# A change to a kernel

A Trainium2 kernel in Tile. Each change is traced through the code before it is run; then its result is given, and at the end why.

## The inputs

From the reference program:

~~~python
D_MODEL = 1024
BATCH = 1
SEQ = 512
DEPTH = 2
CHUNK = 64
Q_BLOCK = 128
N_MIXERS = 2
ATTN_HEADS = 8
ATTN_HEAD_DIM = 64
ATTN_WIDTH = ATTN_HEADS * 2 * ATTN_HEAD_DIM
ROPE_DIM = ATTN_HEAD_DIM // 4
ROPE_THETA = 500000.0
CONV_WIDTH = 3
CONV_CH = D_MODEL
D_FF = -(-8 * D_MODEL // (3 * 256)) * 256
ALPHA = (2 * DEPTH) ** 0.25
BETA = (8 * DEPTH) ** -0.25
N_ATTN_LAYERS = (DEPTH + 1) // 2
N_CONV_LAYERS = DEPTH // 2
LN_EPS = 1e-5
NEG_INF = -1e30
DEPTH_2 = 1
N_HEADS_ATTN = 8
N_KV_HEADS = 2
HEAD_DIM_ATTN = 64
ATTN_GROUP = N_HEADS_ATTN // N_KV_HEADS
WINDOW = 128
ATTN_BLOCK = WINDOW
N_REL_BUCKETS = 32
REL_MAX_DISTANCE = 128
N_HEADS_MLSTM = 4
HEAD_DIM_MLSTM = 128
MLSTM_CHUNK = 64
CONV_WIDTH_2 = 5
ATTN_Q_W = N_HEADS_ATTN * HEAD_DIM_ATTN
ATTN_KV_W = N_KV_HEADS * HEAD_DIM_ATTN
MLSTM_W = N_HEADS_MLSTM * HEAD_DIM_MLSTM
MLSTM_GATE_W = 2 * 2 * N_HEADS_MLSTM
MERGE_W = 2 * D_MODEL
D_IN_PROJ = sum(IN_SPLITS)
N_GROUPS = 4
EXPERTS_PER_GROUP = 8
TOP_K_EXPERT = 2
def setup_inputs(seed=0):
    out = dict(first_inputs(seed))
    for name, value in second_inputs(seed + 1).items():
        if name != "x":
            out[name + "_2"] = value
    return out
def setup_inputs(seed=0):
    import zlib
    import numpy as np
    out = dict(_drawn_inputs(seed))
    spreads = {}
    factors = {'attn_lambda_q2': 5.712,
     'attn_subln_g': 2.909,
     'norm1_g_2': 3.376,
     'attn_q_gain_2': 6.664,
     'attn_k_gain_2': 7.375,
     'attn_sink_2': 8.0,
     'mlstm_conv_b_2': 18.733,
     'mlstm_out_gain_2': 4.933,
     'merge_b_2': 7.072,
     'norm2_g_2': 2.704,
     'b_router_group_2': 3.343,
     'b_router_expert_2': 3.149}
    for name, (base, spread) in spreads.items():
        noise = np.random.default_rng([zlib.crc32(name.encode()), seed]).standard_normal(out[name].shape)
        drawn = base * np.exp(spread * noise) if base else spread * noise
        out[name] = __import__('jax').numpy.asarray(drawn.astype(out[name].dtype))
    for name, factor in factors.items():
        out[name] = (out[name] * factor).astype(out[name].dtype)
    return out
~~~

## The kernel

This version passes the check below. Parts that the changes do not touch are left out, as marked.

~~~python
import math
from contextlib import ExitStack
from itertools import chain, islice
import concourse.bass as bass
import concourse.tile as tile
from concourse import mybir
from concourse._compat import with_exitstack
F32 = mybir.dt.float32
F32R = mybir.dt.float32r
BF16 = mybir.dt.bfloat16
I32 = mybir.dt.int32
U32 = mybir.dt.uint32
# ... lines 13 to 18 left out
P = 128
T = 512
NT = T // P
D = 1024
KD = D // P
# ... lines 24 to 33 left out
def blocks_kernel(ctx: ExitStack, tc: tile.TileContext, a, out):
# ... lines 35 to 41 left out
    psum = ctx.enter_context(tc.tile_pool(name="psum", bufs=4, space=PSUM))
# ... lines 43 to 45 left out
    ring = dense.enter_context(tc.tile_pool(name="ring", bufs=2))
    def pbank(tag, name="pb"):
        return psum.tile([P, T], F32, tag=tag, name=name)
    def split(hi, lo, src):
        act.activation(hi, src, AF.Copy)
        dve.tensor_tensor(out=lo, in0=src, in1=hi.bitcast(F32), op=ALU.subtract)
    class Weights:
        def __init__(self):
            self.plan, self.raw, self.parts, self.n = [], {}, {}, 0
        def add(self, src, kt, cols, gain=None):
            self.plan.append((src, kt, cols, gain))
        def load(self, i):
            if i < len(self.plan) and i not in self.raw:
                src, kt, cols, gain = self.plan[i]
                raw = ring.tile([P, kt, cols], F32, tag="raw", name="raw")
                if callable(src):
                    src(raw)
                else:
                    for k0, k1 in ((0, kt // 2), (kt // 2, kt)) if i == 0 else ((0, kt),):
                        nc.sync.dma_start(raw[:, k0:k1], src[k0 * P:k1 * P].rearrange("(k p) c -> p k c", p=P))
                if gain is not None:
                    nc.gpsimd.tensor_tensor(out=raw, in0=raw, in1=gain().unsqueeze(2).to_broadcast([P, kt, cols]),
                                            op=ALU.mult)
                self.raw[i] = raw
        def prepare(self, i):
            if i < len(self.plan) and i not in self.parts:
                self.load(i)
# ... lines 73 to 76 left out
                for k0, k1 in ((0, hk), (hk, kt))[:kt]:
                    split(hi[:, k0:k1], lo[:, k0:k1], self.raw[i][:, k0:k1])
                self.parts[i] = (hi, lo)
        def get(self):
            i = self.n
            self.n += 1
            self.prepare(i)
            self.load(i + 1)
            self.prepare(i + 1)
            self.load(i + 2)
            return self.parts.pop(i)
    W = Weights()
    def weave(*streams):
        live = [[0, n, g] for g, n in streams]
        while live:
            e = min(live, key=lambda e: e[0] / e[1])
            e[0] += 1
            if next(e[2], live) is live:
                live.remove(e)
    def run(gen):
        for _ in gen:
            pass
    def mm3(ps, ah, al, bh, bl, start, stop):
        pe.matmul(ps, al, bh, start=start, stop=False)
        pe.matmul(ps, ah, bl, start=False, stop=False)
        pe.matmul(ps, ah, bh, start=False, stop=stop)
# ... lines 103 to 129 left out
    def to_T_half(xt, src, t, g):
        ps = psum.tile([P, 4, P], F32, tag="m", name="tp")
        for j in range(4):
            pe.transpose(ps[:, j, :], src[:, j * P:(j + 1) * P], ident)
        split(xt[0][:, 4 * g:4 * g + 4, t * P:(t + 1) * P],
              xt[1][:, 4 * g:4 * g + 4, t * P:(t + 1) * P], ps)
    def to_T(xt, src, t):
        for g in range(2):
            to_T_half(xt, src[:, g * 512:(g + 1) * 512], t, g)
    VEC = {}
    vecs = const.tile([P, P], F32, tag="vecs", name="vecs")
    def load_vectors(pool):
# ... lines 142 to 154 left out
        act.activation(vecs, vps, AF.Copy)
# ... lines 156 to 160 left out
    def make_bias(pool):
# ... lines 162 to 166 left out
        ps = pbank("m", "bps")
        pe.matmul(ps[0:8], tab, oh, start=True, stop=True)
        sb = pool.tile([8, T], F32, tag="pr1", name="sb")
        act.activation(sb, ps[0:8], AF.Copy)
        nc.gpsimd.dma_start(bias_dram, sb)
    class Norm:
        def __init__(self, g, b):
            self.g = lnp.tile([P, D], F32, tag="g", name="g")
            self.b = lnp.tile([P, D], F32, tag="b", name="b")
            nc.gpsimd.dma_start(self.g, bcast_rows(g, D))
            nc.gpsimd.dma_start(self.b, bcast_rows(b, D))
            self.sums = small.tile([P, NT, 2], F32, tag="lns", name="lns", bufs=2)
        def residual(self, t, half, ps):
            sl = X[:, t, half * 512:(half + 1) * 512]
            dve.scalar_tensor_tensor(out=sl, in0=sl, scalar=ALPHA, in1=ps, op0=ALU.mult, op1=ALU.add,
                                     accum_out=self.sums[:, t, half:half + 1])
            self.scr = ps
        def tile(self, t):
            x, s = X[:, t, :], self.sums[:, t]
            nm = small.tile([P, 2], F32, tag="lnm", name="lnm")
            for i, c in enumerate((HALF_MEAN, 1.0)):
                dve.tensor_scalar(out=nm[:, i:i + 1], in0=s[:, 0:1], scalar1=s[:, 1:2], scalar2=-c / D,
                                  op0=ALU.add, op1=ALU.mult)
            ss = small.tile([P, 2], F32, tag="nss", name="nss")
            for hh in range(2):
                act.activation(self.scr, x[:, hh * 512:(hh + 1) * 512], AF.Square, scale=HALF_MEAN,
                               bias=nm[:, 0:1], accum_out=ss[:, hh:hh + 1])
            dve.scalar_tensor_tensor(out=x, in0=x, scalar=nm[:, 1:2], in1=self.g, op0=ALU.add, op1=ALU.mult)
            rs = rms_scale(ss, LN_EPS)
            dve.scalar_tensor_tensor(out=x, in0=x, scalar=rs, in1=self.b, op0=ALU.mult, op1=ALU.add)
    HALF_MEAN = (0.5 / D) ** 0.5
    def rms_half(t, hh, ss, scr):
        act.activation(scr, X[:, t, hh * 512:(hh + 1) * 512], AF.Square, scale=HALF_MEAN,
                       accum_out=ss[:, hh:hh + 1])
    def rms_scale(ss, eps):
        h = small.tile([P, 1], F32, tag="ns1", name="ns1")
        dve.tensor_scalar(out=h, in0=ss[:, 0:1], scalar1=ss[:, 1:2], scalar2=0.5 * eps,
                          op0=ALU.add, op1=ALU.add)
        rs = small.tile([P, 1], F32, tag="nrs", name="nrs")
        newton(rs, h, 1)
        return rs
    def out_parts(nk):
        parts = [(k, min(4, nk - k)) for k in range(0, nk, 4)]
        return parts, (parts if len(parts) == 2 else [parts[-1]] + parts[:-1])
    def plan_out(w, nk, first=None):
        for half, pp in enumerate(out_parts(nk)):
            for k0, kt in (first if half == 0 and first else pp):
                W.add(w[k0 * P:(k0 + kt) * P, half * 512:(half + 1) * 512], kt, 512)
    def out_half0(kh, kl, nk, fin, first=None):
        banks = [None] * NT
        seen = 0
        for k0, kt in first or out_parts(nk)[0]:
            wh, wl = W.get()
            for t in range(NT):
                if banks[t] is None:
                    banks[t] = pbank("g", "po")
                for k in range(kt):
                    mm3(banks[t], kh[:, k0 + k, t * P:(t + 1) * P], kl[:, k0 + k, t * P:(t + 1) * P],
                        wh[:, k, :], wl[:, k, :], seen + k == 0, seen + k == nk - 1)
                if seen + kt == nk:
                    fin(t, 0, banks[t])
                yield
            seen += kt
    def out_half1(kh, kl, nk, fin, done):
        pp = out_parts(nk)[1]
        banks = [None] * NT
        seen = 0
        for k0, kt in pp[:-2]:
            wh, wl = W.get()
            for t in range(NT):
                if banks[t] is None:
                    banks[t] = pbank("g", "po")
                for k in range(kt):
                    mm3(banks[t], kh[:, k0 + k, t * P:(t + 1) * P], kl[:, k0 + k, t * P:(t + 1) * P],
                        wh[:, k, :], wl[:, k, :], seen + k == 0, False)
                yield
            seen += kt
        ws = [(k0, kt) + W.get() for k0, kt in pp[-2:]]
        for t in range(NT):
            if banks[t] is None:
                banks[t] = pbank("g", "po")
            s = seen
            for k0, kt, wh, wl in ws:
                for k in range(kt):
                    mm3(banks[t], kh[:, k0 + k, t * P:(t + 1) * P], kl[:, k0 + k, t * P:(t + 1) * P],
                        wh[:, k, :], wl[:, k, :], s == 0, s == nk - 1)
                    s += 1
# ... lines 254 to 259 stand in the diff
            for evac, (wh, wl) in zip(evacs, ws):
                ps = psum.tile([P, 256], F32, tag="g", name="pq")
                for k in range(KD):
                    mm3(ps, xt[0][:, k, t * P:(t + 1) * P], xt[1][:, k, t * P:(t + 1) * P],
                        wh[:, k, :], wl[:, k, :], k == 0, k == KD - 1)
                evac(t, ps)
                yield
# ... lines 267 to 284 stand in the diff
        load_xt(t)
    with tc.tile_pool(name="att", bufs=2, side="right", reuse_waits="tile") as ap_, \
            tc.tile_pool(name="att1", bufs=1, side="right", reuse_waits="tile") as a1:
        V = a1.tile([P, NT, D], F32, tag="V", name="V")
        oT = (a1.tile([P, KD, T], F32R, tag="oh", name="oh"), a1.tile([P, KD, T], F32R, tag="ol", name="ol"))
        plan_out(a["attn_w_o"][0], KD, WO_FIRST)
        def rotary(x):
            v = x.rearrange("p t (c e) -> p t c e", e=64)
            x1, x2 = v[:, :, :, 0:8], v[:, :, :, 8:16]
            cc = rope[:, 0].unsqueeze(2).to_broadcast([P, NT, 4, 8])
            ss = rope[:, 1].unsqueeze(2).to_broadcast([P, NT, 4, 8])
            tmp = ap_.tile([P, 4, NT * 4, 8], F32, tag="pr1", name="rt")
            tmp = [tmp[:, i].rearrange("p (t c) e -> p t c e", c=4) for i in range(4)]
            for o, i0, i1 in ((0, x1, cc), (1, x2, ss), (2, x2, cc), (3, x1, ss)):
                dve.tensor_tensor(out=tmp[o], in0=i0, in1=i1, op=ALU.mult)
# ... lines 300 to 313 stand in the diff
                pe.transpose(ps[:, t * P:(t + 1) * P], qk[n, h // 2][:, t, h % 2 * P:(h % 2 + 1) * P], ident)
            return ps
        def head_start(h):
            kT = ap_.tile([P, 2, T], F32R, tag="kT", name="kT")
            qT = ap_.tile([P, 2, 2, T], F32R, tag="qT", name="qT")
            up, down = slice(0, 64), slice(64, P)
            ps = head_turned("k", h)
            for c, rows in enumerate((up, down)):
                split(kT[up, c], kT[down, c], ps[rows])
            ps = head_turned("q", h)
            for c, rows in enumerate((up, down)):
                split(qT[up, c, 0], qT[down, c, 0], ps[rows])
                split(qT[down, c, 1], qT[up, c, 1], ps[rows])
            return dict(kT=kT, qT=qT, o=ap_.tile([P, NT, P], F32, tag="o", name="o"),
                        ss=ap_.tile([P, NT], F32, tag="ss", name="ss"))
        def head_scores(u):
            t, qT, kT = u["t"], u["qT"], u["kT"]
            nk = (t + 1) * P
            mx = small.tile([P, 2], F32, tag="mx", name="mx")
            sm = small.tile([P, 2], F32, tag="sm", name="sm")
            S = []
            for c in range(2):
                s = pbank("m", "sc")
                for i in (1, 0):
                    pe.matmul(s[:, :nk], qT[:, c, i, t * P:(t + 1) * P], kT[:, c, :nk], start=i == 1, stop=i == 0)
                dve.memset(s[0:64, nk - 64:nk], NEG)
                dve.reduce_max(out=mx[:, c:c + 1], in_=s[:, :nk], axis=AX.X)
                S.append(s)
            dve.tensor_scalar(out=mx, in0=mx, scalar1=-0.125, scalar2=None, op0=ALU.mult)
            pr = [ap_.tile([P, T], F32, tag=f"pr{c}", name="pr") for c in range(2)]
            for c in range(2):
                act.activation(pr[c][:, :nk], S[c][:, :nk], AF.Exp, bias=mx[:, c:c + 1], scale=0.125,
                               accum_out=sm[:, c:c + 1])
            rc = small.tile([P, 2], F32, tag="rc", name="rc")
            dve.reciprocal(rc, sm)
            cf = small.tile([P, 1], F32, tag="cf", name="cf")
            dve.scalar_tensor_tensor(out=cf, in0=sm[:, 0:1], scalar=nlam, in1=rc[:, 1:2],
                                     op0=ALU.mult, op1=ALU.mult)
            dve.scalar_tensor_tensor(out=pr[0][:, :nk], in0=pr[1][:, :nk], scalar=cf,
                                     in1=pr[0][:, :nk], op0=ALU.mult, op1=ALU.add)
            u["pr"], u["rc"] = pr[0], rc
        def head_turn(u):
            pr, t = u["pr"], u["t"]
            nk = (t + 1) * P
            pt = pbank("m", "pta")
            for b in range(t + 1):
                pe.transpose(pt[:, b * P:(b + 1) * P], pr[:, b * P:(b + 1) * P], ident)
            u["aT"] = ap_.tile([P, T], F32, tag="aT", name="aT", bufs=1)
            act.activation(u["aT"][:, :nk], pt[:, :nk], AF.Copy)
        def head_values(u):
            h, t, rc, o, ss, aT = (u[n] for n in ("h", "t", "rc", "o", "ss", "aT"))
            po = pbank("m", "pov")
            for b in range(t + 1):
                pe.matmul(po[:, :P], aT[:, b * P:(b + 1) * P], V[:, b, h * P:(h + 1) * P],
                          start=b == 0, stop=b == t)
            act.activation(o[:, t, :], po[:, :P], AF.Copy, scale=rc[:, 0:1])
            act.activation(po[:, P:2 * P], po[:, :P], AF.Square, scale=rc[:, 0:1], accum_out=ss[:, t:t + 1])
        def head_norm(u, t0, t1):
            o, ss = u["o"], u["ss"]
            rs = small.tile([P, NT], F32, tag="rs4", name="rs4")
            rsqrt(rs[:, t0:t1], ss[:, t0:t1], t1 - t0, LN_EPS, 1.0 / P)
            for t in range(t0, t1):
                dve.tensor_scalar(out=o[:, t, :], in0=o[:, t, :], scalar1=rs[:, t:t + 1], scalar2=None,
                                  op0=ALU.mult)
        def head_out(u, t0, t1):
            h, o, sl = u["h"], u["o"], slice(t0 * P, t1 * P)
            pt = pbank("m", "pto")
            for t in range(t0, t1):
                pe.transpose(pt[:, t * P:(t + 1) * P], o[:, t, :], ident)
            act.activation(oT[0][:, h, sl], pt[:, sl], AF.Copy, scale=gsub)
            dve.scalar_tensor_tensor(out=oT[1][:, h, sl], in0=pt[:, sl], scalar=gsub,
                                     in1=oT[0][:, h, sl].bitcast(F32), op0=ALU.mult, op1=ALU.subtract)
        def attend():
            units = [dict(h=h, t=t) for h in range(8) for t in range(NT)]
            n = len(units)
            heads = {0: head_start(0)}
            ends = {i: (0, NT) for i in range(NT - 1, n - 1, NT)} | {n - 2: (0, NT - 1), n - 1: (NT - 1, NT)}
            for i in range(n + 2):
                if i < n:
                    u = units[i]
                    h = u["h"]
                    u.update(heads[h])
                    head_scores(u)
                    if u["t"] == 2 and h + 1 < 8:
                        heads[h + 1] = head_start(h + 1)
                    yield
                if i > 1:
                    head_values(units[i - 2])
                    if i - 2 in ends:
                        head_norm(units[i - 2], *ends[i - 2])
                    yield
                if 0 < i <= n:
                    head_turn(units[i - 1])
                    yield
                if i - 3 in ends:
                    head_out(units[i - 3], *ends[i - 3])
            yield
            head_out(units[n - 1], *ends[n - 1])
        norm0 = Norm(a["ln1_g"][0], a["ln1_b"][0])
        gsub = a1.tile([P, 1], F32, tag="gsub", name="gsub")
        nc.sync.dma_start(gsub, a["attn_subln_g"].rearrange("a b -> b a"))
        rope = a1.tile([P, 2, NT, 8], F32, tag="rope", name="rope")
        nc.sync.dma_start(rope, a["c_rope"].rearrange("(t p) c e -> p c t e", p=P))
# ... lines 417 to 429 stand in the diff
        lam2 = a1.tile([P, 2], F32, tag="lam2", name="lam2")
        dve.reduce_sum(out=lam2, in_=lp, axis=AX.X)
        act.activation(lam2, lam2, AF.Exp)
        nlam = a1.tile([P, 1], F32, tag="nlam", name="nlam")
# ... lines 434 to 444 stand in the diff
        run(att)
        run(fill)
        xt = new_xt()
        def done0(t, xt=xt):
            norm0.tile(t)
            to_T(xt, X[:, t, :], t)
        run(out_half1(oT[0], oT[1], KD, norm0.residual, done0))
    def plan_cols(w, c0, n=256, gain=None):
        W.add(w[:, c0:c0 + n], KD, n, gain)
    def proj_T(xt, evac, nk=KD):
        wh, wl = W.get()
        for f in range(2):
            ps = pbank("g", "pT")
            for k in range(nk):
                mm3(ps, wh[:, k, f * P:(f + 1) * P], wl[:, k, f * P:(f + 1) * P],
                    xt[0][:, k], xt[1][:, k], k == 0, k == nk - 1)
            evac(f, ps)
            yield
    def proj_T_first(xt, *evacs):
        ws = [W.get() for _ in evacs]
        ps = [[pbank("g", "pT") for _ in range(2)] for _ in evacs]
        for h0, h1 in ((0, 256), (256, 512)):
            for c, (wh, wl) in enumerate(ws):
                for f in range(2):
                    for k in range(KD):
                        mm3(ps[c][f][:, h0:h1], wh[:, k, f * P:(f + 1) * P], wl[:, k, f * P:(f + 1) * P],
                            xt[0][:, k, h0:h1], xt[1][:, k, h0:h1], k == 0, k == KD - 1)
                    if h1 == 512:
                        evacs[c](f, ps[c][f])
    def plan_ffn(l):
        for c in range(KF // 2):
            plan_cols(a["ffn_w_gate"][l], 256 * c)
            plan_cols(a["ffn_w_up"][l], 256 * c)
        plan_out(a["ffn_w_down"][l], KF)
    def swiglu(l, xt, norm, done, prep=None):
        with tc.tile_pool(name="ffn", bufs=1, side="right", reuse_waits="tile") as fp, \
                tc.tile_pool(name="ffw", bufs=2, side="right", reuse_waits="tile") as fw:
            hh = fp.tile([P, KF, T], F32R, tag="hh", name="hh")
            hl = fp.tile([P, KF, T], F32R, tag="hl", name="hl")
            for c in range(KF // 2):
                sg = [fw.tile([P, T], F32, tag=f"sg{f}", name="sg", bufs=1) for f in range(2)]
                def gate(f, ps):
                    act.activation(sg[f], ps, AF.Silu)
                def up(f, ps):
                    dve.tensor_tensor(out=sg[f], in0=sg[f], in1=ps, op=ALU.mult)
                    split(hh[:, 2 * c + f, :], hl[:, 2 * c + f, :], sg[f])
                if c == 0:
                    proj_T_first(xt, gate, up)
                else:
                    run(proj_T(xt, gate))
                    run(proj_T(xt, up))
            if prep is not None:
                prep(fw)
            run(out_half0(hh, hl, KF, norm.residual))
            run(out_half1(hh, hl, KF, norm.residual, done))
    plan_ffn(0)
    norm1 = Norm(a["ln2_g"][0], a["ln2_b"][0])
    xn = new_xt()
    def done1(t, xt=xn):
        norm1.tile(t)
        to_T(xt, X[:, t, :], t)
    for c in range(4):
        for g in (1, 2, 0):
            plan_cols(a["conv_w_in"][0], 1024 * g + 256 * c)
    plan_out(a["conv_w_out"][0], KD)
    swiglu(0, xt, norm1, done1)
    xt = xn
    with tc.tile_pool(name="cnv", bufs=1, side="right", reuse_waits="tile") as cp, \
            tc.tile_pool(name="cnw", bufs=2, side="right", reuse_waits="tile") as cw:
        yT = (cp.tile([P, KD, T], F32R, tag="yh", name="yh"), cp.tile([P, KD, T], F32R, tag="yl", name="yl"))
        u = [cp.tile([P, T + 2], F32, tag=f"u{i}", name="u") for i in range(4)]
        for i in range(4):
            dve.memset(u[i][:, 0:2], 0.0)
        for c in range(4):
            cg = [cw.tile([P, T], F32, tag=f"cg{f}", name="cg") for f in range(2)]
            yy = [cw.tile([P, T], F32, tag=f"yy{f}", name="yy") for f in range(2)]
            def cgate(f, ps):
                act.activation(cg[f], ps, AF.Copy)
            def conv(f, ps):
                ch, uu, y = 2 * c + f, u[2 * (c % 2) + f], yy[f]
# ... lines 525 to 533 left out
            if c == 0:
                proj_T_first(xt, cgate, conv)
            else:
                run(proj_T(xt, cgate))
                run(proj_T(xt, conv))
            run(proj_T(xt, bgate))
        plan_ffn(1)
        norm2 = Norm(a["ln1_g"][1], a["ln1_b"][1])
        xt = new_xt()
        def done2(t, xt=xt):
            norm2.tile(t)
            to_T(xt, X[:, t, :], t)
        run(out_half0(yT[0], yT[1], KD, norm2.residual))
        run(out_half1(yT[0], yT[1], KD, norm2.residual, done2))
# ... lines 548 to 552 left out
    def done3(t, xt=h1):
# ... lines 554 to 560 left out
        for hh in range(2):
            y = pool.tile([P, 512], F32, tag=f"sg{hh}", name="h1", bufs=1)
            cs = slice(hh * 512, (hh + 1) * 512)
            act.activation(y, X[:, t, cs], AF.Copy, scale=rs)
            to_T_half(xt, y, t, hh)
    GATE_ROWS = ((0, 0), (32, 8), (64, 4), (96, 12))
    def gate_weights(dst):
        raw = ml.tile([P, KD, 16], F32, tag="gmr", name="gmr")
        nc.gpsimd.dma_start(raw, a["w_in_2"][0][:, 2816:2832].rearrange("(k p) c -> p k c", p=P))
        nc.gpsimd.memset(dst, 0.0)
        for col, src in GATE_ROWS:
            dve.tensor_copy(dst[:, :, col:col + 4], raw[:, :, src:src + 4])
    def plan_block2():
# ... lines 574 to 582 left out
        W.add(gate_weights, KD, P, norm1_gain)
        for c in range(2):
            cols(2304 + 256 * c)
        for i, wb in enumerate((a["w_branch_attn_2"][0], a["w_branch_mlstm_2"][0])):
            for c in range(4):
                cols(2832 + 1024 * i + 256 * c)
                W.add(wb[:, 256 * c:256 * c + 256], 4, 256)
# ... lines 590 to 594 left out
    swiglu(1, xt, norm3, done3, prep3)
    lnx.close()
    left = ctx.enter_context(ExitStack())
    ml = left.enter_context(tc.tile_pool(name="ml", bufs=1, side="right", reuse_waits="tile"))
# ... lines 599 to 611 left out
    for i, key in enumerate(("attn_q_gain_2", "attn_k_gain_2")):
# ... lines 613 to 636 left out
    def proj_attn():
        yield from proj_tm(h1, *[lambda t, ps, c=c: act.activation(qa[:, t, 256 * c:256 * c + 256], ps, AF.Copy)
                                 for c in range(2)])
        yield from proj_tm(h1, lambda t, ps: act.activation(kv[:, t, :], ps, AF.Copy))
# ... lines 641 to 647 left out
    def proj_qk_m():
        for c in range(4):
            def conv5(f, ps):
                ch = 2 * c + f
                x = cw_[f]
                act.activation(x[:, 2:T + 2], ps, AF.Copy)
# ... lines 654 to 662 left out
            yield from proj_T(h1, conv5)
    def proj_v_m():
        for c in range(2):
            yield from proj_tm(h1, lambda t, ps: act.activation(
                va_[:, t, 2 * c:2 * c + 2, 0:P], ps.rearrange("p (h e) -> p h e", e=P), AF.Copy))
    def proj_gates():
# ... lines 669 to 674 left out
        gh, gl = W.get()
        ps = pbank("g", "pgm")
        for k in range(KD):
            mm3(ps, gh[:, k], gl[:, k], h1[0][:, k, :], h1[1][:, k, :], k == 0, k == KD - 1)
        act.activation(grow, ps, AF.Identity, bias=gb_)
        yield
    def window_attn():
        up, down = slice(0, 64), slice(64, P)
        def turn(x):
            ps = pbank("m", "wt")
# ... lines 685 to 687 left out
        def parts(dst, rows_hi, rows_lo, ps, rows, i):
            gain = wgain[rows, i:i + 1]
            act.activation(dst[rows_hi], ps[rows], AF.Copy, scale=gain)
            dve.scalar_tensor_tensor(out=dst[rows_lo], in0=ps[rows], scalar=gain, in1=dst[rows_hi].bitcast(F32),
                                     op0=ALU.mult, op1=ALU.subtract)
        ps = turn(kv[:, :, 0:P])
        for g, rows in enumerate((up, down)):
            parts(kT[:, g, 0], up, down, ps, rows, 1)
            parts(kT[:, g, 1], down, up, ps, rows, 1)
        yield
        def queries(i):
            ps = turn(qa[:, :, i * P:(i + 1) * P])
            qT = w2.tile([P, 2, T], F32R, tag="qT", name="qT")
            for j, rows in enumerate((up, down)):
# ... lines 702 to 704 left out
        yield
        units = [dict(t=t, g=i // 2, i=i) for i in range(4) for t in range(NT)]
        for n in range(len(units) + 1):
            if n < len(units):
# ... lines 709 to 713 left out
                yield
            if n > 0:
                yield from window_values(units[n - 1])
    def window_scores(u):
# ... lines 718 to 722 left out
        for j in range(2):
            s = pbank("m", "ws")
# ... lines 725 to 742 left out
    def window_values(u):
# ... lines 744 to 746 left out
        for j in range(2):
            pt = pbank("m", "wpt")
# ... lines 749 to 751 left out
            act.activation(p_[:, :nb * P], pt[:, :nb * P], AF.Copy)
            pT.append(p_)
        yield
# ... lines 755 to 762 left out
        yield
    def branch_T(y, scales=None):
        for i in range(4):
            ps = pbank("m", "btp")
            for t in range(NT):
                pe.transpose(ps[:, t * P:(t + 1) * P], y[:, t, i * P:(i + 1) * P], ident)
            if scales is None:
                split(yT[0][:, i, :], yT[1][:, i, :], ps)
            else:
                act.activation(yT[0][:, i, :], ps, AF.Copy, scale=scales(i))
                dve.scalar_tensor_tensor(out=yT[1][:, i, :], in0=ps, scalar=scales(i),
                                         in1=yT[0][:, i, :].bitcast(F32), op0=ALU.mult, op1=ALU.subtract)
            yield
    run(proj_attn())
# ... lines 777 to 779 left out
    def gemms():
        yield from proj_qk_m()
        yield from proj_v_m()
        yield from proj_gates()
    weave((gemms(), 17), (window_attn(), 50))
    def proj_o():
        for c in range(2):
# ... lines 787 to 791 left out
            yield from proj_tm(h1, gate)
# ... lines 793 to 805 left out
    def gate_rows():
# ... lines 807 to 816 left out
        act.activation(lf, l[64:128], AF.Copy)
# ... lines 818 to 824 left out
        yield
# ... lines 826 to 849 left out
        yield
# ... lines 851 to 858 left out
        for n, (lo, hi) in enumerate(PAIRS):
# ... lines 860 to 862 left out
        yield
        ps = psum.tile([P, 2, NT, 64], F32, tag="m", name="gps")
# ... lines 865 to 867 left out
        act.activation(acol[:, 0:4, :], ps[:, 0], AF.Copy)
        act.activation(floor, ps[:, 1], AF.Exp, scale=-1.0)
        ps = psum.tile([P, 6, 64], F32, tag="m", name="gps2")
        for n in range(6):
            pe.transpose(ps[:, n, :], R[:, n, :], ident[:64, :64])
        act.activation(acol[:, 4:10, :], ps, AF.Copy)
        gp.close()
        yield
    def mlstm_head(h):
# ... lines 877 to 888 left out
        yield
        prev = None
        for i in range(NT + 1):
            if i < NT:
# ... lines 893 to 914 left out
                yield
            if prev is not None:
# ... lines 917 to 927 left out
                act.activation(hh[:, n, :], ov[:, 0, 0:P], AF.Copy, scale=den[:, 0:1])
# ... lines 929 to 932 left out
                yield
# ... lines 934 to 940 left out
        yield
    run(gate_rows())
# ... lines 943 to 946 left out
    def merge(i, out_cb):
        for c in range(4):
# ... lines 949 to 951 left out
            yield from proj_T(h1, gate)
            yield from proj_T(yT, lambda f, ps: out_cb(2 * c + f, tg[f], ps), nk=4)
    def merge_a(d, g, ps):
        dve.scalar_tensor_tensor(out=ua[:, d, :], in0=g, scalar=1.0, in1=ps, op0=ALU.add, op1=ALU.mult)
    def mlstm():
        for h in range(4):
            yield from mlstm_head(h)
    weave((merge(0, merge_a), 16), (mlstm(), 40))
    run(branch_T(om, lambda i: vec("mlstm_out_gain_2", i)))
# ... lines 961 to 969 left out
    run(merge(1, merge_m))
# ... lines 971 to 977 left out
    SLOTS = 64
# ... lines 979 to 981 left out
    RING = [("pcs", "piece")] * 6 + [("ring", t) for t in ("raw", "raw", "whi", "whi", "wlo", "wlo")] \
# ... lines 983 to 1046 left out
    def turn_half(t, hh):
        xT[t, hh] = r2.tile([P, 4, P], F32, tag="xT", name="xT", bufs=3)
        ps = psum.tile([P, 4, P], F32, tag="m", name="rtp")
        for j in range(4):
            pe.transpose(ps[:, j, :], X[:, t, (4 * hh + j) * P:(4 * hh + j + 1) * P], ident)
        act.activation(xT[t, hh], ps, AF.Copy)
# ... lines 1053 to 1081 left out
    GRP = 4
# ... lines 1083 to 1093 left out
    first = []
    def place(t):
# ... lines 1096 to 1100 left out
        if t == 0:
            first.extend(psum.tile([P, 2, GRP * SLOTS], F32, tag="g", name="fst") for _ in range(4))
        oh = groups[0][0]
        for d in range(KD):
            for part, h in enumerate((h2l, h2h)):
                pe.matmul(first[d // 2][:, d % 2], h[:, t, d * P:(d + 1) * P], oh[:, t],
                          start=t + part + d % 2 == 0, stop=t == NT - 1 and part == 1 and d % 2 == 1)
# ... lines 1108 to 1111 left out
    run(out_half0(uT[0], uT[1], KD, fin2))
    wo2 = [W.get() for _ in range(2)]
    for t in range(NT):
        ps = pbank("m", "po")
        for i, (wh, wl) in enumerate(wo2):
            for k in range(4):
                kk = 4 * i + k
                mm3(ps, uT[0][:, kk, t * P:(t + 1) * P], uT[1][:, kk, t * P:(t + 1) * P],
                    wh[:, k, :], wl[:, k, :], kk == 0, kk == KD - 1)
# ... lines 1121 to 1138 left out
    for i, ps in enumerate(first):
        act.activation(groups[0][1][:, 2 * i:2 * i + 2, :], ps, AF.Copy)
# ... lines 1141 to 1163 left out
    for i, s_ in enumerate((s1, s2)):
# ... lines 1165 to 1170 left out
    act.activation(tw3[:, :, :, 0], tok.unsqueeze(2).to_broadcast([P, NT, E_]), AF.Copy)
    act.activation(tw[:, :, 3 * E_:], tok.unsqueeze(2), AF.Copy)
# ... lines 1173 to 1179 left out
    def gather(oh, xg, n, d0, d1):
        per = T // n
        for d in range(d0, d1, per):
            ps = psum.tile([P, per, n], F32, tag="m", name="gat")
            for i in range(per):
                cs = slice((d + i) * P, (d + i + 1) * P)
                for t in range(NT):
                    for part, h in enumerate((h2l, h2h)):
                        pe.matmul(ps[:, i, :], h[:, t, cs], oh[:, t], start=t == 0 and part == 0,
                                  stop=t == NT - 1 and part == 1)
            act.activation(xg[:, d:d + per, :], ps, AF.Copy)
    LOW, HIGH = slice(0, 64), slice(64, 128)
    def slot_rows(n, oh, wt, idx, w):
        ps = psum.tile([SLOTS, n, 4], F32, tag="m", name="sr")
# ... lines 1194 to 1198 left out
        act.activation(w, ps[:, :, 1], AF.Copy)
# ... lines 1200 to 1208 left out
    def hidden(xs, pc_, w, s=None):
        gu = pbank("g", "gu")
# ... lines 1211 to 1214 left out
        s = x2.tile([SLOTS, T], F32, tag="s", name="s") if s is None else s
# ... lines 1216 to 1220 left out
    def turned(s):
        ps = psum.tile([P, 4, SLOTS], F32, tag="m", name="htp")
# ... lines 1223 to 1225 left out
        act.activation(hT, ps, AF.Copy)
        return hT
    def down(hT, pc_, idx):
        y = pbank("g", "y")
        for f in range(4):
            st = dict(start=f == 0, stop=f == 3)
            for c, rows in enumerate((LOW, HIGH)):
                pe.matmul(y[rows], hT[:, f, :], pc_[4 + f // 2][:, f % 2, c * 512:(c + 1) * 512], **st)
        yt = scr[LOW, next(turn) % 2, :]
        for c, rows in enumerate((LOW, HIGH)):
            act.activation(yt[:, c * 512:(c + 1) * 512], y[rows], AF.Copy)
# ... lines 1237 to 1245 left out
    def late_hidden(oh, wt, pc_):
        xr = scr[LOW, 2, :]
        for c in range(2):
            ps = pbank("m", "lg")
            for t in range(NT):
                for part, h in enumerate((h2l, h2h)):
                    pe.matmul(ps[LOW], oh[:, t], h[:, t, c * 512:(c + 1) * 512],
                              start=t == 0 and part == 0, stop=t == NT - 1 and part == 1)
            act.activation(xr[:, c * 512:(c + 1) * 512], ps[LOW], AF.Copy)
        slot_rows(1, lambda t, r: oh[:, t], wt, late_i, late_w)
        xg = scr[:, 3, 0:T].rearrange("p (k n) -> p k n", n=SLOTS)
        ps = psum.tile([P, KD, SLOTS], F32, tag="m", name="ltp")
        for k in range(KD):
            pe.transpose(ps[:, k, :], xr[:, k * P:(k + 1) * P], ident[:64, :64])
        act.activation(xg, ps, AF.Copy)
# ... lines 1261 to 1351 left out
def kernel(**inputs):
    import numpy as np
    import concourse.bacc as bacc
    from concourse.bass_utils import run_bass_kernel_spmd
# ... lines 1356 to 1364 left out
~~~

## The check

Each version is built for the chip and then run in the instruction-level simulator with its race detector on. The run must end, and the outputs must be finite and agree with the reference within bounds. A version can fail by a data race, a semaphore race, a deadlock, NaN or inf, wrong values, a read of memory that it has not written, or a refusal by the build. The simulator fills memory that was never written with NaN and refuses most reads of bytes that still belong to an earlier tile. Tile gives a tile its slot at its first write; tiles of one tag take their slots in the order in which the code first writes them, while other ready work may be reordered; a deadlock over slots is found when the kernel is built. The race detector takes semaphore waits and drains, with what follows from them, as order. Queue order serves between TensorE's matmuls and transposes, except in the row-tile case below; on another engine it does not order a compute instruction's write after an earlier compute instruction's read, whatever the distance. It also counts as data races, when nothing orders them, two engines on one PSUM bank and 32-partition quadrant, reads included; two matmuls from different row tiles of one tiling mode into one bank and quadrant; and two Pool instructions in which different Q7 cores both read or both write the same 16 partitions, the cores being counted from each operand's start partition. A wait on an engine's compute instruction covers its earlier compute instructions. Most reads of SBUF or PSUM bytes last written under another tensor's name are refused, padding included.

## Change 1, to the kernel above

~~~diff
--- before.py
+++ after.py
@@ -254,6 +254,25 @@
             fin(t, 1, banks[t])
             done(t)
             yield
+    def plan_wide(w):
+        for k0 in (0, 4):
+            W.add(w[k0 * P:(k0 + 4) * P], 4, 512)
+    def proj_wide(xt, evac):
+        banks = [None] * NT
+        def part(t, j, w):
+            if banks[t] is None:
+                banks[t] = pbank("g", "pq")
+            for k in range(4):
+                kk = 4 * j + k
+                mm3(banks[t], xt[0][:, kk, t * P:(t + 1) * P], xt[1][:, kk, t * P:(t + 1) * P],
+                    w[0][:, k, :], w[1][:, k, :], kk == 0, kk == KD - 1)
+            if j == 1:
+                evac(t, banks[t])
+        for j in range(2):
+            w = W.get()
+            for t in range(NT):
+                part(t, j, w)
+                yield
     def proj_tm(xt, *evacs):
         ws = [W.get() for _ in evacs]
         for t in range(NT):
@@ -267,18 +286,23 @@
     xt = new_xt()
     wq = a["attn_w_qkv"][0]
     def plan_v(c):
-        W.add(wq[:, 2048 + 256 * c:2304 + 256 * c], KD, 256)
+        plan_wide(wq[:, 2048 + 512 * c:2560 + 512 * c])
     def plan_qk(c):
-        W.add(wq[:, 256 * c:256 * c + 256], KD, 256)
-        W.add(wq[:, 1024 + 256 * c:1280 + 256 * c], KD, 256)
-    ATT_WEAVE = ((12, 21), (12, 24), (10, 21), (2, 9), (4, 9), (4, 12), (7, 2))
+        for k0 in (0, 4):
+            def load(raw, k0=k0):
+                for i in range(2):
+                    nc.sync.dma_start(raw[:, :, 256 * i:256 * i + 256],
+                                      wq[k0 * P:(k0 + 4) * P, 1024 * i + 256 * c:1024 * i + 256 * c + 256]
+                                      .rearrange("(k p) c -> p k c", p=P))
+            W.add(load, 4, 512)
+    ATT_WEAVE = ((8, 4), (8, 11), (8, 24), (8, 13), (8, 11), (4, 15), (4, 12), (7, 8))
     WO_FIRST = [(0, 4), (4, 2), (6, 1), (7, 1)]
+    plan_qk(0)
     plan_v(0)
-    for c in range(4):
-        plan_qk(c)
-        if c in (1, 2):
-            plan_v(c)
-    plan_v(3)
+    plan_qk(1)
+    plan_qk(2)
+    plan_v(1)
+    plan_qk(3)
     load_xt(0)
     W.load(0)
     for t in range(1, NT):
@@ -300,14 +324,18 @@
             dve.tensor_tensor(out=x1, in0=tmp[0], in1=tmp[1], op=ALU.subtract)
             dve.tensor_tensor(out=x2, in0=tmp[2], in1=tmp[3], op=ALU.add)
         def proj_v(c):
-            yield from proj_tm(xt, lambda t, ps: act.activation(V[:, t, 256 * c:256 * c + 256], ps, AF.Copy))
+            yield from proj_wide(xt, lambda t, ps: act.activation(V[:, t, 512 * c:512 * c + 512], ps, AF.Copy))
         qk = {}
         def proj_qk(pair):
-            for n in "qk":
-                x = ap_.tile([P, NT, 256], F32, tag=n, name=n, bufs=2 if n == "q" else 1)
-                yield from proj_tm(xt, lambda t, ps: act.activation(x[:, t, :], ps, AF.Copy))
-                rotary(x)
-                qk[n, pair] = x
+            x = {n: ap_.tile([P, NT, 256], F32, tag=n, name=n, bufs=2 if n == "q" else 1) for n in "qk"}
+            def evac(t, ps):
+                for i, n in enumerate("qk"):
+                    act.activation(x[n][:, t, :], ps[:, 256 * i:256 * i + 256], AF.Copy)
+                if t == NT - 1:
+                    for n in "qk":
+                        rotary(x[n])
+                        qk[n, pair] = x[n]
+            yield from proj_wide(xt, evac)
         def head_turned(n, h):
             ps = pbank("m", "pt" + n)
             for t in range(NT):
@@ -417,13 +445,12 @@
         lv = ap_.tile([P, 6, 64], F32, tag="pr1", name="lv")
         for i, n in enumerate(("q1", "k1", "q2", "k2")):
             nc.sync.dma_start(lv[:, i, :], bcast_rows(a["attn_lambda_" + n], 64))
-        first_v = proj_v(0)
+        first = proj_qk(0)
         for t in range(NT):
             split(xt[0][:, :, t * P:(t + 1) * P], xt[1][:, :, t * P:(t + 1) * P],
                   X[:, t, :].rearrange("p (k e) -> p k e", e=P))
             load_x(t)
-            next(first_v)
-        run(first_v)
+            next(first)
         act.mul(gsub, gsub, 1.0 - LAM_INIT)
         lp = lv[:, 4:6]
         dve.tensor_tensor(out=lp, in0=lv[:, 0:4:2, :], in1=lv[:, 1:4:2, :], op=ALU.mult)
@@ -434,11 +461,11 @@
         dve.tensor_tensor(out=nlam, in0=lam2[:, 1:2], in1=lam2[:, 0:1], op=ALU.subtract)
         dve.tensor_scalar(out=nlam, in0=nlam, scalar1=LAM_INIT, scalar2=None, op0=ALU.subtract)
         with tc.manual_schedule(engines={ET.PE}):
-            run(proj_qk(0))
+            run(first)
             load_vectors(ap_)
             make_bias(ap_)
         wo = out_half0(oT[0], oT[1], KD, norm0.residual, WO_FIRST)
-        fill = chain(proj_qk(1), proj_v(1), proj_qk(2), proj_v(2), proj_qk(3), proj_v(3), wo)
+        fill = chain(proj_v(0), proj_qk(1), proj_qk(2), proj_v(1), proj_qk(3), wo)
         att = attend()
         for parts, steps in ATT_WEAVE:
             weave((islice(fill, parts), parts), (islice(att, steps), steps))
~~~

### Trace

**Step 1. The diff, hunk by hunk.**
- Hunk 1 adds `plan_wide`, which plans two ring entries of 4x512, and `proj_wide`, which holds four "g" banks over two `W.get()` calls and yields 8 times.
- Hunk 2: `plan_v` becomes wide. `plan_qk` plans two callable loads of q and k columns side by side. `ATT_WEAVE` and the plan order change.
- Hunk 3: `proj_v` and `proj_qk` use `proj_wide`. The q and k tiles (tags "q" bufs 2, "k" bufs 1) are filled together, and both rotaries run at the last t.
- Hunk 4: the first projection beside the `xt` split is now `proj_qk(0)`.
- Hunk 5: `run(first)` finishes it, and `fill` becomes v0, qk1, qk2, v1, qk3, wo.

**Step 2. Does the plan order match the get order?** The plan is qk0, v0, qk1, qk2, v1, qk3, with two entries each, then `plan_out`. The gets are `first` = qk0, then `chain(proj_v(0), proj_qk(1), proj_qk(2), proj_v(1), proj_qk(3), wo)`. They match.

**Step 3. Are the callable loads right?** `load` binds k0 by default argument and c by the call. `raw` is [P,4,512]. i=0 fills columns 0:256 from `wq` columns 256c, and i=1 fills 256:512 from 1024+256c. Every byte of `raw` is written before `split`. The entry size is 4x512 = 2048 elements, as 8x256 was. `evac` reads `ps[:, 256*i:256*i+256]`, which agrees.

**Step 4. Is a PSUM bank overrun or its group broken?** A [P,512] fp32 output is one 2 KiB bank, the limit the Trainium skill gives for one matmul. Each t has its own bank, with start at kk==0 and stop at kk==7. Four "g" banks are held and four exist (`bufs=4`). Each bank is evacuated at j=1 before the next generator opens its own four.

**Step 5. The first projection.** Trip t splits `xt` columns t, then `next(first)` multiplies part(t,0), which reads those columns only. Four calls finish j=0, and `run(first)` does j=1 and the evacuations. `rope` is loaded before the rotary.

**Step 6. Counting `attend` steps.** i=0 yields once and i=1 twice. Each i from 2 to 31 yields three times, so iteration i ends at step 3i. Scores of i≥2 are step 3i-2, values 3i-1, turn 3i. `head_out(units[i-3])` stands after the turn's yield, so it is traced in step 3i+1.
- `head_start(h+1)` is traced at step 12h+4: heads 1 to 7 at steps 4, 16, 28, 40, 52, 64, 76.
- The cumulative step totals in the new `ATT_WEAVE` are 4, 15, 39, 52, 63, 78, 90, 98.
- `islice` stops without pulling a further item, and on a tie `min` takes the first stream, the fill.

**Step 7. Are q, k and V ready for `attend`?**
- Values of unit 0 come at step 5, in round 2; v0 finished in round 1.
- Head 2 starts at step 16, after qk1 (round 2). Head 4 starts at 40, after qk2 (round 3). Head 6 starts at 64, after qk3 (round 5).
- Head 4's first values are unit 16, i=18, step 53; v1 ended in round 4.

All of these are written before they are read.

**Step 8. Does the single "k" slot deadlock?** In round 3 (8 parts, 24 steps) the first write of k(2) is fill part index 4, at ratio 4/8. The attend stream has then done 12 of 24, steps 16 to 27. The tie goes to the fill, so that write is traced just before step 28, where `head_start(3)` reads k(1). The write must wait for k(1)'s release. `head_start(3)` needs "m" banks and the kT and qT slots of head 1, whose last scores are unit 7, step 19. None of these depends on k(2), and ready work may pass the blocked copy. No cycle shows in the printed lines. In round 5, k(3) follows step 52, so it is in order.

**Step 9. Is `oT` written before `wo` reads it?** `out_half0` with `WO_FIRST` reads heads 0-3, then 4-5, then 6, then 7, four yields each.
- Round 6 `(4, 15)`: the part reads heads 0-3. Head 3 ends at unit 15, i=18, and its `head_out` is traced in step 55. It is written.
- Round 7 `(4, 12)`: `attend` stands at step 78. Both ratios are 0, so the fill goes first: `W.get()`, then t=0 with k = 0, 1, reading `kh[:, 4]` and `kh[:, 5]`. Head 4 (unit 19, i=22) was traced in step 67. Head 5 (unit 23, i=26) is traced after the yield that is step 78, so in step 79. That step has not run.

So `mm3` reads `oT[0][:, 5, 0:128]` and `oT[1][:, 5, 0:128]` before `act.activation(oT[0][:, h, sl], ...)` is traced for h=5. Dependencies follow trace order, so Tile orders the write after this read and not before it.

**Step 10. Did the old constants have the same gap?** The old totals were 21, 45, 66, 75, 84, 96, 98, and the old fill reached part (4,2) at step 84. Step 79 had then passed. The gap is new.

**Step 11. The remaining parts of `wo`.**
- Round 8 starts at step 90. The fill goes first and reads head 6, whose unit 27 has i=30, so `head_out` comes in step 91. This is again one step early.
- Part (7,1) at t=0 is fill index 4, ratio 4/7 = 0.571, when the attend stream has done 5 of 8, step 95. Head 7's `head_out` for t 0 to 2 is at i=33, in step 97. It is read too early as well.
- In the old `(7, 2)`, index 4 came after step 98.

**Step 12. What does the early read find?** `oT` is a bufs=1 tile already placed by head 0's write. Its head 5 columns have no other printed writer than `head_out`. The bytes were never written, or still belong to an earlier tile. NaN in the sums would follow, but the unwritten read comes first.

**Step 13. Weighing.** The weight plan, PSUM banks, V order and the k slot hold on the printed lines. The head 5 read in round 7 is certain on every schedule, since the trace order fixes it; heads 6 and 7 repeat it later. The forecast is a read of memory not yet written, with NaN as the less likely label.

Verdict before the run: it reads memory that it has not written, or goes out of bounds (chance of passing: 4 in 100).

### Result

The version read memory that it had not written, or went out of bounds.

~~~text
RuntimeError: Attempt to read data for sbuf tensor ol_97 (id: 14) accessed memory that's uninitialized
~~~

## Trying a fix

Steps 9 and 11 found it: `ol_97` is `oT[1]`, read uninitialized by `wo` before `head_out` is traced for heads 5, 6 and 7. `attend` must have done 79 steps before part (4,2), 91 before (6,1), 97 before (7,1) and 98 before its t=3.

~~~diff
--- before.py
+++ after.py
@@ -296,5 +296,5 @@
                                       .rearrange("(k p) c -> p k c", p=P))
             W.add(load, 4, 512)
-    ATT_WEAVE = ((8, 4), (8, 11), (8, 24), (8, 13), (8, 11), (4, 15), (4, 12), (7, 8))
+    ATT_WEAVE = ((8, 4), (8, 11), (8, 24), (8, 13), (8, 11), (4, 16), (4, 12), (4, 6), (3, 1))
     WO_FIRST = [(0, 4), (4, 2), (6, 1), (7, 1)]
     plan_qk(0)
~~~

The totals become 4, 15, 39, 52, 63, 79, 91, 97, 98. Part (7,1) at t=0 reads columns written in step 97; step 98 then comes before t=1, and t=3 is left to `run(fill)`. The first five rounds stay, so q, k and V keep their order. The four "g" banks of `wo` are unchanged. What remains is a race or wrong value that the early stop hid, in the k slot or the wide projections; that seems less likely than a pass. Chance of passing: 86 in 100.

The patched version passed the check.

The pass confirms that the patched totals order `head_out` before `wo` reads heads 5 to 7. The message showed only the first refused read; heads 6 and 7 rest on the count. The patched version was not run on a chip. The patch cures the fault and keeps the wide projections; it only moves `wo` parts later against `attend`. The splits `(4, 6)` and `(3, 1)` were not tested alone. Placing `head_out` before the turn's yield would mend heads 5 and 6, not head 7.

## Why change 1 failed

Deciding rule, from the code: trace order is the order of the calls, and Tile builds its dependencies from it, so a read traced first never waits for the later write. The older list had reached step 84 before part `(4, 2)`, which protected it.

On a chip (not run) the matmul would multiply leftover SBUF bytes into the projection, so the result would be harmed.

The trace in hindsight. Step 9 decided it, and its count of steps 78 and 79 holds. So do the 12-of-24 point in step 8 and the 4/7 against 5/8 point in step 11.

The message settles step 12's alternative: the bytes were uninitialized, not another tile's. Step 8's k-slot doubt closes too, since the patched version keeps that round and passes.

Step 11's early reads, heads 6 and 7, were not reached by the failing run. The patched version has neither: part `(6, 1)` begins at 91, and `(7, 1)` at 97, with step 98 traced before its t=1.

To carry over. When step counts of an interleaving of generators change, total the consumer's and producer's steps at each round boundary, resolve ties, and check that the producer's write, including code after a yield, has been traced before the first read.
